# A change to a kernel

A Trainium2 kernel in raw Bass. Each change is traced through the code before it is run; then its result is given, and at the end why.

## The inputs

From the reference program:

~~~python
D_MODEL = 1024
BATCH = 1
SEQ = 512
DEPTH = 1
DEC_BATCH = 1
DEC_SEQ = 32
PAST_LEN = 1024
CHUNK = 64
Q_BLOCK = 128
ML_CHUNK = CHUNK
ML_HEADS = 4
ML_DK = 128
ML_DV = 128
SC_W = 512
CONV_W = 3
DA_HEADS = 4
DA_DQK = 64
DA_DV = 2 * DA_DQK
BR_W = 512
N_BRANCH = 3
D_FF = 2816
EPS = 1e-6
SPLIT_SIZES = (ML_HEADS * ML_DK, ML_HEADS * ML_DK, ML_HEADS * ML_DV, ML_HEADS * ML_DV, ML_HEADS, ML_HEADS,
               SC_W, SC_W, SC_W,
               DA_HEADS * 2 * DA_DQK, DA_HEADS * 2 * DA_DQK, DA_HEADS * DA_DV,
               N_BRANCH * D_MODEL)
IN_WIDTH = sum(SPLIT_SIZES)
kernel_name = "hybrid_mlstm_shortconv_diffattn_stream_step"
_drawn_inputs = setup_inputs
def setup_inputs(seed: int = 0) -> dict:
    key = jax.random.key(seed)
    ks = jax.random.split(key, 24)
    nrm = jax.random.normal
    f = jnp.float32
    return {
        "x_prompt": nrm(ks[0], (BATCH, SEQ, D_MODEL), f),
        "x_sample": nrm(ks[1], (DEC_BATCH, DEC_SEQ, D_MODEL), f),
        "cache_k": nrm(ks[2], (DEPTH, DEC_BATCH, PAST_LEN, DA_HEADS, 2 * DA_DQK), f),
        "cache_v": nrm(ks[3], (DEPTH, DEC_BATCH, PAST_LEN, DA_HEADS, DA_DV), f),
        "state_C": 0.1 * nrm(ks[4], (DEPTH, DEC_BATCH, ML_HEADS, ML_DK, ML_DV), f),
        "state_n": 0.1 * nrm(ks[5], (DEPTH, DEC_BATCH, ML_HEADS, ML_DK), f),
        "state_m": 0.5 * nrm(ks[6], (DEPTH, DEC_BATCH, ML_HEADS), f),
        "state_conv": nrm(ks[7], (DEPTH, DEC_BATCH, CONV_W - 1, SC_W), f),
        "state_ffn": nrm(ks[8], (DEPTH, DEC_BATCH, CONV_W - 1, 2 * D_FF), f),
        "norm1": 1.0 + 0.02 * nrm(ks[9], (DEPTH, D_MODEL), f),
        "w_in": nrm(ks[10], (DEPTH, D_MODEL, IN_WIDTH), f) * D_MODEL ** -0.5,
        "b_if": jnp.stack([0.1 * nrm(ks[11], (DEPTH, ML_HEADS), f),
                           3.0 + 0.1 * nrm(ks[12], (DEPTH, ML_HEADS), f)], axis=1),
        "ml_norm": 1.0 + 0.02 * nrm(ks[13], (DEPTH, ML_HEADS, ML_DV), f),
        "w_sc_conv": nrm(ks[14], (DEPTH, CONV_W, SC_W), f) * CONV_W ** -0.5,
        "da_lambda": 0.1 * nrm(ks[15], (DEPTH, 4, DA_DQK), f),
        "da_norm": 1.0 + 0.02 * nrm(ks[16], (DEPTH, DA_DV), f),
        "w_branch": nrm(ks[17], (DEPTH, N_BRANCH, BR_W, D_MODEL), f) * BR_W ** -0.5,
        "w_out": nrm(ks[18], (DEPTH, D_MODEL, D_MODEL), f) * D_MODEL ** -0.5,
        "norm2": 1.0 + 0.02 * nrm(ks[19], (DEPTH, D_MODEL), f),
        "w_up": nrm(ks[20], (DEPTH, D_MODEL, 2 * D_FF), f) * D_MODEL ** -0.5,
        "w_fconv": nrm(ks[21], (DEPTH, CONV_W, 2 * D_FF), f) * CONV_W ** -0.5,
        "w_down": nrm(ks[22], (DEPTH, D_FF, D_MODEL), f) * D_FF ** -0.5,
        "norm_f": 1.0 + 0.02 * nrm(ks[23], (D_MODEL,), f),
    }
def setup_inputs(seed=0):
    import zlib
    import numpy as np
    out = dict(_drawn_inputs(seed))
    spreads = {}
    factors = {'state_n': 3.988,
     'state_m': 3.271,
     'ml_norm': 8.0,
     'da_norm': 7.165,
     'norm2': 2.753,
     'norm_f': 2.909}
    for name, (base, spread) in spreads.items():
        noise = np.random.default_rng([zlib.crc32(name.encode()), seed]).standard_normal(out[name].shape)
        drawn = base * np.exp(spread * noise) if base else spread * noise
        out[name] = __import__('jax').numpy.asarray(drawn.astype(out[name].dtype))
    for name, factor in factors.items():
        out[name] = (out[name] * factor).astype(out[name].dtype)
    return out
~~~

## The kernel

This version passes the check below. Parts that the changes do not touch are left out, as marked.

~~~python
import concourse.bass as bass
from concourse import mybir
from contextlib import ExitStack
F32 = mybir.dt.float32
F32R = mybir.dt.float32r
ALU = mybir.AluOpType
ACT = mybir.ActivationFunctionType
AX = mybir.AxisListType
P = 128
DM = 1024
KD = DM // P
TP, TS, PAST = 512, 32, 1024
S0 = TP + 4
T = S0 + TS
HALF = T // 2
TILES = [(0, P), (P, P), (2 * P, P), (3 * P, P), (S0, TS)]
H = 4
BW = 512
DFF = 2816
JF = DFF // P
JU = 2 * JF
EPS = 1e-6
LAM_INIT = 0.2
NEG = -1e30
NRAW, NSPLIT = 2, 3
GROUP = KD * P
W_IN_AT = dict(mq=0, mk=512, mv=1024, mo=1536, sb=2056, sc=2568, sx=3080, dq=3592, dk=4104, dv=4616)
GATES_AT, BRANCH_AT = 2048, 5128
ML_ORDER = (4, 0, 1, 2, 3)
def streaming_encoder_step(nc, x_prompt, x_sample, cache_k, cache_v, state_C, state_n, state_m, state_conv,
# ... lines 31 to 34 left out
    ORDER, block_of = [], {}
    def add(kind, *a):
        block_of[(kind, *a)] = len(block_of)
        ORDER.append((kind, a, block_of[(kind, *a)]))
    def unit(kind, *a):
        ORDER.append((kind, a, None))
    add("small")
    for c in range(5):
        add("xT", c)
    add("rstd")
    unit("norm", 0)
    add("if")
    add("mk", 0)
    unit("lam")
    for name, j in [("mk", 1), ("tok", ("mk", 0)), ("mk", 2), ("tok", ("mk", 1)), ("mk", 3),
                    ("tok", ("mk", 2)), ("mq", 0), ("tok", ("mk", 3)), ("mq", 1), ("mq", 2), ("mq", 3),
                    ("mv", 0), ("mv", 1), ("tok", ("mv", 0)), ("mv", 2), ("tok", ("mv", 1)), ("mv", 3),
                    ("tok", ("mv", 2)), ("gtr", 0), ("dk", 0), ("tok", ("mv", 3))]:
        add(name, j)
    ml_fill = [[("dk", 1)], [("tok", ("dk", 0)), ("dk", 2)], [("tok", ("dk", 1)), ("dk", 3)],
               [("tok", ("dk", 2)), ("dv", 0)], [("tok", ("dk", 3)), ("dv", 1)], [("tok", ("dv", 0)), ("dv", 2)],
               [("tok", ("dv", 1)), ("dv", 3)], [("tok", ("dv", 2)), ("dq", 0)], [("tok", ("dv", 3)), ("dq", 1)],
               [("dq", 2)]]
    for u in range(5):
        for stage in range(3):
# ... lines 60 to 95 left out
        add("wo", j)
    unit("norm", 1)
    for j in range(0, JF, 2):
        for part in range(2):
            add("up", j, part)
            add("up", j + 1, part)
    add("state")
    for j in range(KD):
        add("dn", j)
    add("norm", 2)
    for j in range(KD):
        add("yT", j)
    up_index = {a: m for m, a in enumerate(a for kind, a, _ in ORDER if kind == "up")}
    j_of, part_of = [a[0] for a in up_index], [a[1] for a in up_index]
    BY_DVE = {"small", "xT", "tok", "gtr", "sx", "sb", "pr", "wo", "up", "dn", "state"}
    drained, count = {}, {"act": 0, "dve": 0}
    for kind, a, n in ORDER:
# ... lines 113 to 119 left out
        if kind in W_IN_AT or kind == "wo":
# ... lines 121 to 131 left out
    for kind, a, n in ORDER:
# ... lines 133 to 144 left out
    AHEAD = NSPLIT - 1
    tmp_slot, tmp_before, tmp_done, holder = {}, {}, {}, [None, None]
    def tmp_user(key, sem_name, value, slot=None):
        slot = (len(tmp_slot)) % 2 if slot is None else slot
        tmp_slot[key], tmp_before[key], tmp_done[key] = slot, holder[slot], (sem_name, value)
        holder[slot] = (sem_name, value)
    n_yl = 0
    for kind, a, n in ORDER:
        if kind in ("wo", "dn"):
# ... lines 154 to 157 left out
        elif kind in ("mo", "sb"):
# ... lines 159 to 169 left out
    with ctx:
        def sem(name):
            return ctx.enter_context(nc.semaphore(name))
        def up32(n):
            return (n + 31) // 32 * 32
        top = [up32(nc.sbuf_base)]
        def place(name, shape, at=None, dt=F32):
            size = 4
            for n in shape[1:]:
                size *= n
            here = top[0] if at is None else at
            if at is None:
                top[0] += up32(size)
                assert top[0] <= nc.sbuf_top, top[0] - nc.sbuf_top
            return nc.alloc_sbuf_tensor_at(name, shape, dt, offset=here)
        def span(floats):
            at = top[0]
            top[0] += up32(4 * floats)
            return at
        D = ctx.enter_context(nc.psum_tensor("D", [P, 4, 512], F32))
        X = ctx.enter_context(nc.psum_tensor("X", [P, 4, 512], F32))
# ... lines 191 to 194 left out
        H_AT = span(2 * KD * T)
        h_h = place("h_h", [P, KD, T], H_AT, F32R)
        h_l = place("h_l", [P, KD, T], H_AT + 4 * KD * T, F32R)
# ... lines 198 to 220 left out
        M_AT, G_AT, K_AT = span(KD * T), span(KD * T), span(7360)
        Q_AT, DQ_AT, DK_AT, DV_AT, WORK_AT = span(4 * T), span(4 * T), span(4 * T), span(2560), span(2564)
        assert top[0] <= nc.sbuf_top, top[0] - nc.sbuf_top
        END_AT = top[0]
        small_a = place("small_a", [49, P], M_AT)
        small_b = place("small_b", [2 * JU, P], M_AT + 512)
        small_c = place("small_c", [66, 2, P], M_AT + 1024)
# ... lines 228 to 232 left out
        hn_x = place("hn_x", [P, 4, T], Q_AT)
        ssum = {1: place("ssum1", [P, T], DK_AT), 2: place("ssum2", [P, T], H_AT)}
        rstd = [place("rstd0", [P, T], DK_AT)[:], tmp[:, 1, :],
                place("rstd2", [P, T], H_AT + up32(4 * T))[:]]
# ... lines 237 to 264 left out
        A_AT = K_AT + up32(8 * (T + 2)) + 16 * T
# ... lines 266 to 278 left out
        FF_AT = M_AT + 8 * JF * T
# ... lines 280 to 283 left out
        Y_AT = H_AT + 2 * up32(4 * T)
# ... lines 285 to 299 left out
        S = sems
        def wait_drained(eng, n):
            e, v = drained[n]
            eng.wait_ge(S[e + "_drained"], v)
        def wait_tmp_free(eng, key):
            if tmp_before[key]:
                name, v = tmp_before[key]
                eng.wait_ge(S[name], v)
        def tmp_of(key):
            return tmp[:, tmp_slot[key], :]
        def dbuf(n):
            return D[:, 2 * (n % 2):2 * (n % 2) + 2, 0:HALF]
        def two(ap):
            return ap.rearrange("p (a b) -> p a b", a=2)
        def src_tok(name, j):
            return {"mk": mkT[:, j, :], "mv": f_tmp[:, j % 2, :], "dk": dkT[:, j, :], "dv": f_tmp[:, j % 2, :]}[name]
        def raw_view(g):
            item, k0, m, c0 = GROUPS[g]
            slot = raw[:, ITEMS.index(item) % NRAW, :]
            if item[0] == "if":
                return slot[:, 0:KD * 2 * H].rearrange("p (k f) -> p k f", k=KD)
            width = {"pr": 512, "dn": P}.get(item[0], 256)
            kc = {"pr": 4, "dn": 11}.get(item[0], KD)
            return slot[:, 0:kc * width].rearrange("p (k f) -> p k f", k=kc)[:, k0:k0 + m, c0:c0 + P]
        def split_view(w, g):
            m, f = GROUPS[g][2], 36 if GROUPS[g][0][0] == "if" else P
            return w[:, g % NSPLIT, 0:m * f].rearrange("p (k f) -> p k f", k=m)
        def wait_raw(eng, g):
            i = ITEMS.index(GROUPS[g][0])
            eng.wait_ge(raw_in[i % NRAW], 16 * (i // NRAW + 1))
        def wait_split_slot(eng, g):
            if g >= NSPLIT:
                name, v = group_used[g - NSPLIT]
                eng.wait_ge(S[name], v)
        def splits(n):
            return range(first_group[n] + AHEAD, first_group.get(n + 1, len(GROUPS)) + AHEAD)
        block = ctx.enter_context(nc.Block())
        @block.sync
        def _(sp):
            for c in range(4):
                sp.dma_start(x_t[:, c, :], x_prompt[0, P * c:P * c + P, :]).then_inc(x_in[c], 16)
            for i, item in enumerate(ITEMS):
                if i >= NRAW:
                    v = last_group[ITEMS[i - NRAW]] + 1
                    sp.wait_ge(S["wh_ready"], v)
                    sp.wait_ge(S["wl_ready"], v)
                kind = item[0]
                rows, width = slice(0, DM), 256
                if kind == "if":
                    src, at, width = w_in[0], GATES_AT, 2 * H
                elif kind in W_IN_AT:
                    src, at = w_in[0], W_IN_AT[kind] + 256 * item[1]
                elif kind == "gt":
                    src, at = w_in[0], BRANCH_AT + DM * item[1] + 256 * item[2]
                elif kind == "pr":
                    src, at, width, rows = w_branch[0, item[1]], 512 * item[2], 512, slice(0, BW)
                elif kind == "wo":
                    src, at = w_out[0], 256 * item[1]
                elif kind == "up":
                    src, at = w_up[0], DFF * item[1] + 256 * item[2]
                else:
                    src, at, width, rows = w_down[0], P * item[1], P, slice(11 * P * item[2], 11 * P * (item[2] + 1))
                k = (rows.stop - rows.start) // P
                sp.dma_start(raw[:, i % NRAW, 0:k * width].rearrange("p (k f) -> p k f", k=k),
                             src[rows, at:at + width].rearrange("(k p) f -> p k f", p=P))\
                    .then_inc(raw_in[i % NRAW], 16)
            for q in range(4):
                e, v = drained[block_of[("yT", 2 * q + 1)]]
                sp.wait_ge(S[e + "_drained"], v)
                f = slice(256 * q, 256 * q + 256)
                sp.dma_start(y_p[0].rearrange("(c p) f -> p c f", p=P)[:, :, f], yst[:, :, f]).then_inc(S["y_out"], 16)
                sp.dma_start(y_s[0][:, f], yst_s[0:TS, f]).then_inc(S["y_out"], 16)
            sp.wait_ge(S["y_out"], 8 * 16)
            sp.wait_ge(S["out_k"], 32)
            sp.wait_ge(S["out_v"], 32)
            sp.wait_ge(S["out_m"], 32)
            sp.wait_ge(S["out_C"], 64)
            sp.wait_ge(S["state_out"], 64)
        @block.gpsimd
        def _(pool):
            g = nc.gpsimd
            chain = [0]
            def link(ins):
                chain[0] += 1
                ins.then_inc(S["pool_chain"], 1)
                pool.wait_ge(S["pool_chain"], chain[0])
            link(g.memset(ident[:], 0.0))
            g.affine_select(out=ident[:], in_=ident[:], compare_op=ALU.not_equal, fill=1.0, base=0,
                            pattern=[[-1, P]], channel_multiplier=1).then_inc(S["const_ready"], 1)
            g.memset(mean_w[:], 1.0 / DM).then_inc(S["const_ready"], 1)
            g.memset(xT[:, :, TP:S0], 0.0).then_inc(S["const_ready"], 1)
            link(g.memset(causal[:], 0.0))
            g.affine_select(out=causal[:], in_=causal[:], compare_op=ALU.is_ge, fill=NEG, base=0,
                            pattern=[[1, P]], channel_multiplier=-1).then_inc(S["const_ready"], 1)
            g.memset(eps[:], EPS).then_inc(S["const_ready"], 1)
            g.memset(m_half[:], -0.5).then_inc(S["const_ready"], 1)
            g.memset(C_p[:], 0.0).then_inc(S["const_ready"], 1)
            link(g.memset(sel[0:H], 0.0))
            g.affine_select(out=sel[0:H], in_=sel[0:H], compare_op=ALU.not_equal, fill=1.0, base=0,
                            pattern=[[-1, H], [0, P]], channel_multiplier=1).then_inc(S["const_ready"], 1)
            def rstd_small(x, scale, out, done):
                link(g.tensor_scalar(x, x, 1.0 / P, EPS, ALU.mult, ALU.add))
                link(g.tensor_tensor(x, x, m_half[0:x.shape[0], 0:1].to_broadcast(list(x.shape)), ALU.pow))
                g.tensor_tensor(out, x, scale, ALU.mult).then_inc(S[done], 1)
            def low_g(j):
                pool.wait_ge(S["gh_ready"], j + 1)
                g.tensor_tensor(g_l[:, j, :], acc[:, 0, j % 2, :], g_h[:, j, :].bitcast(F32), ALU.subtract)\
                    .then_inc(S["gl_ready"], 1)
            for kind, a, n in ORDER:
# ... lines 409 to 426 left out
                elif kind == "ml" and a[0] == 0:
                    u, c = a[1], ML_ORDER[a[1]]
                    L = TILES[c][1]
                    pool.wait_ge(S["ml_w"], u + 1)
                    if u >= 1:
                        pool.wait_ge(S["ml_num"], u)
                    wait_drained(pool, block_of[("tok", ("mk", 3))])
                    g.tensor_tensor(kw[0:L], mk_tok[0:L, c], w_ml[0:L, :, L - 1:L].to_broadcast([L, H, P]),
                                    ALU.mult).then_inc(S["ml_kw"], 1)
                elif kind == "ml" and a[0] == 1:
                    u, c = a[1], ML_ORDER[a[1]]
                    L = TILES[c][1]
# ... lines 439 to 447 left out
                elif kind == "tok" and a[0] in (("dk", 3), ("dv", 3)):
# ... lines 449 to 451 left out
                    pool.dma_start(op[0, 0].rearrange("(c p) h d -> p c (h d)", p=P), tok[:, 0:4, :])\
                        .then_inc(S[so], 16)
                    pool.dma_start(os[0, 0].rearrange("t h d -> t (h d)"), tok[0:TS, 4, :]).then_inc(S[so], 16)
                elif kind == "gtr":
                    pool.wait_ge(S["rows_dve"], 6)
                    pool.dma_start(p_m[0, 0].unsqueeze(1), row["m"][:, TP - 1:TP],
                                   allow_slow_non_contiguous=True).then_inc(S["out_m"], 16)
                    pool.dma_start(s_m[0, 0].unsqueeze(1), row["m"][:, T - 1:T],
                                   allow_slow_non_contiguous=True).then_inc(S["out_m"], 16)
                elif kind == "sx":
                    j = a[0]
# ... lines 463 to 480 left out
                elif kind == "at" and a[0] == 3:
# ... lines 482 to 490 left out
                    link(g.tensor_copy(yh, src))
                    g.tensor_tensor(yl, src, yh.bitcast(F32), ALU.subtract).then_inc(S["yc_split"], 1)
                elif kind == "at" and a[0] == 0 and a[1] == 1:
                    for y in (yc_h, yc_l):
                        last = g.memset(y[:, :, TP:S0].bitcast(F32), 0.0)
                    last.then_inc(S["yc_spare"], 1)
                elif kind == "norm" and a[0] == 0:
                    for j in range(1, KD, 2):
                        pool.wait_ge(S["hh_act"], j + 1)
                        g.tensor_tensor(h_l[:, j, :], hn_x[:, j % 4, :], h_h[:, j, :].bitcast(F32), ALU.subtract)\
                            .then_inc(S["hl_pool"], 1)
                    g.memset(mv_tok[:, :, :, P:P + 1], 1.0).then_inc(S["const_ready"], 1)
                elif kind == "up":
                    j, part = a
# ... lines 505 to 507 left out
                    wait_drained(pool, n)
                    g.tensor_copy(buf[:, S0:S0 + 2], hist[:, :, jj])
                    g.tensor_copy(ffn_last[:, 0, :, jj], buf[:, TP:TP + 2])
                    g.tensor_copy(ffn_last[:, 1, :, jj], buf[:, T:T + 2]).then_inc(S["hist_ready"], 1)
                    if m >= 1 and part_of[m - 1] == 1:
                        low_g(j_of[m - 1])
                elif kind == "state":
                    low_g(JF - 1)
                    pool.wait_ge(S["cst_ready"], 2)
                    pool.dma_start(p_ffn[0, 0].rearrange("r (j f) -> (r j) f", f=P), fst[0:2 * JU, 0, :])\
                        .then_inc(S["state_out"], 16)
                    pool.dma_start(s_ffn[0, 0].rearrange("r (j f) -> (r j) f", f=P), fst[0:2 * JU, 1, :])\
                        .then_inc(S["state_out"], 16)
                    pool.dma_start(p_conv[0, 0].rearrange("r (j f) -> (r j) f", f=P), cst[0:8, :])\
# ... lines 522 to 525 left out
        def _(act):
            sc = nc.scalar
            chain = [0]
            def link(ins):
                chain[0] += 1
                ins.then_inc(S["act_chain"], 1)
                act.wait_ge(S["act_chain"], chain[0])
            def small(dst, src):
                act.dma_start(dst, src, allow_slow_non_contiguous=True).then_inc(S["small_in"], 16)
            act.dma_start(x_s[0:TS, :], x_sample[0]).then_inc(S["xs_in"], 16)
            rows = lambda ap: ap.rearrange("(j f) -> j f", f=P)
            small(small_a[0:8, :], rows(norm1[0]))
            small(small_a[8:16, :], rows(norm2[0]))
            small(small_a[16:24, :], rows(norm_f))
            small(small_a[24:36, :], w_sc_conv[0].rearrange("t (j f) -> (t j) f", f=P))
            small(small_a[36:44, :], state_conv[0, 0].rearrange("t (j f) -> (t j) f", f=P))
            small(small_a[44:48, :], ml_norm[0])
            small(small_a[48:49, :], da_norm)
            small(small_b[0:2 * JU, :], state_ffn[0, 0].rearrange("t (j f) -> (t j) f", f=P))
            fc = w_fconv[0].rearrange("t (j f) -> (t j) f", f=P)
            small(small_c[0:66, 0, :], fc[0:66, :])
            small(small_c[0:66, 1, :], fc[66:132, :])
            for c, (_, L) in enumerate(TILES):
                act.wait_ge(x_in[c] if c < 4 else S["xs_in"], 16)
                if c >= 1:
                    act.wait_ge(S["sq_x"], c)
                sc.activation(tmp[0:L].rearrange("p a b -> p (a b)")[:, 0:DM], (x_t[:, c, :] if c < 4 else x_s[0:TS, :]),
                              ACT.Square, accum_out=ssx[0:L, c:c + 1]).then_inc(S["sq_x"], 1)
            def late(dst, src):
                act.dma_start(dst, src, allow_slow_non_contiguous=True).then_inc(S["late_in"], 16)
            late(b_i[:], b_if[0, 0].unsqueeze(1))
            late(b_f[:], b_if[0, 1].unsqueeze(1))
# ... lines 558 to 560 left out
            late(C_s[:, :, P:P + 1], state_n[0, 0].rearrange("h d -> d h").unsqueeze(2))
            def split(g):
                wait_raw(act, g)
                wait_split_slot(act, g)
                src, dst = raw_view(g), split_view(w_h, g)
                if GROUPS[g][0][0] == "if":
                    sc.activation(dst[:, :, 0:H], src[:, :, 0:H], ACT.Copy)
                    sc.activation(dst[:, :, 32:36], src[:, :, H:2 * H], ACT.Copy).then_inc(S["wh_ready"], 1)
                else:
                    sc.activation(dst, src, ACT.Copy).then_inc(S["wh_ready"], 1)
            def high_g(j):
                act.wait_ge(S["g_ready"], j + 1)
                sc.activation(g_h[:, j, :], acc[:, 0, j % 2, :], ACT.Copy).then_inc(S["gh_ready"], 1)
            for g in range(AHEAD):
                split(g)
            def square_block(r, j, n):
                wait_drained(act, n)
                wait_tmp_free(act, ("sq", r, j))
                sc.activation(tmp_of(("sq", r, j)), xT[:, j, :], ACT.Square).then_inc(S["sq_done"], 1)
            for kind, a, n in ORDER:
# ... lines 581 to 593 left out
                elif kind == "wo":
                    j = a[0]
                    wait_drained(act, n)
                    sc.activation(h_h[:, j, :], xT[:, j, :], ACT.Copy, scale=vec[:, KD + j:KD + j + 1])\
                        .then_inc(S["hh_act"], 1)
                    square_block(1, j, n)
                elif kind == "dn":
                    square_block(2, a[0], n)
                elif kind == "norm" and a[0] == 0:
                    for j in range(KD):
                        act.wait_ge(S["hn_dve"], j + 1)
                        sc.activation(h_h[:, j, :], hn_x[:, j % 4, :], ACT.Copy).then_inc(S["hh_act"], 1)
                elif kind == "norm":
                    r = a[0]
# ... lines 608 to 615 left out
                        .then_inc(S["rstd_ready" if r == 1 else "act_drained"], 1)
                elif kind == "if":
                    act.wait_ge(S["dense_done"], n + 1)
                    act.wait_ge(S["late_in"], 6 * 16)
                    sc.activation(two(row["ig"]), dbuf(n)[0:H], ACT.Identity, bias=b_i[:])
                    sc.activation(two(row["lf"]), dbuf(n)[32:32 + H], ACT.Copy).then_inc(S["act_drained"], 1)
                    act.wait_ge(S["rows_dve"], 1)
                    link(sc.activation(row["g"], row["lf"], ACT.Abs))
                    link(sc.activation(row["g"], row["g"], ACT.Exp, scale=-1.0))
                    sc.activation(row["g"], row["g"], ACT.Ln, bias=1.0).then_inc(S["rows_act"], 1)
                    act.wait_ge(S["rows_dve"], 7)
                    sc.activation(row["em"], row["m"], ACT.Exp, scale=-1.0)
                    sc.activation(row["inter"][:, 0:P], row["u"][:, 0:P], ACT.Exp)
                    for col, L in TILES[1:4]:
                        sc.activation(row["inter"][:, col:col + L], row["u"][:, col:col + L], ACT.Exp,
                                      bias=row["m"][:, col - 1:col])
                    sc.activation(row["inter"][:, S0:T], row["u"][:, S0:T], ACT.Exp, bias=m_s[:])\
                        .then_inc(S["rows_act"], 1)
                elif kind in ("mk", "mq", "mv", "dk", "dv", "dq", "sc"):
                    j = a[0]
                    act.wait_ge(S["dense_done"], n + 1)
                    if kind in ("mv", "dv"):
                        if (kind, j) == ("mv", 0):
                            wait_drained(act, block_of[("small",)])
                            act.wait_ge(S["lam_dve"], 3)
                        elif j >= 2:
                            act.wait_ge(S["dense_done"], block_of[("tok", (kind, j - 2))] + 1)
                    if (kind, j) in (("dq", 0), ("sc", 0)):
                        act.wait_ge(S["out_C"], 32 if kind == "dq" else 64)
                    dst = {"mk": mkT, "mq": mqT, "dk": dkT, "dq": dqT, "sc": scb}.get(kind)
                    dst = f_tmp[:, j % 2, :] if dst is None else dst[:, j, :]
                    scale = {"mk": P ** -0.5, "dq": 64 ** -0.5}.get(kind, 1.0)
                    sc.activation(two(dst), dbuf(n), ACT.Copy, scale=scale).then_inc(S["act_drained"], 1)
                elif kind == "ml":
                    stage, u = a
# ... lines 651 to 669 left out
                    else:
# ... lines 671 to 675 left out
                        if u == 4:
# ... lines 677 to 680 left out
                            act.wait_ge(S["out_k"], 32)
                            act.wait_ge(S["dense_done"], block_of[("tok", ("dv", 3))] + 1)
                            act.dma_start(cv[:], cache_v[0, 0].rearrange("(b p) h d -> p b (h d)", p=P))\
                                .then_inc(S["cv_in"], 16)
# ... lines 685 to 750 left out
                elif kind == "up":
# ... lines 752 to 759 left out
                    if part == 1:
                        act.wait_ge(S["conv_done"], up_index[(j, 0)] + 1)
                        wait_tmp_free(act, ("up", j))
                        sc.activation(tmp_of(("up", j)), acc[:, 0, j % 2, :], ACT.Tanh, scale=0.5)\
                            .then_inc(S["th_ready"], 1)
                    if m >= 1 and part_of[m - 1] == 1:
                        high_g(j_of[m - 1])
                elif kind == "state":
                    high_g(JF - 1)
                elif kind == "yT":
                    j = a[0]
                    act.wait_ge(S["dense_done"], n + 1)
                    b = 2 * (n % 2)
                    sc.activation(yst[:, :, P * j:P * j + P], D[:, b, :].rearrange("p (c f) -> p c f", c=4), ACT.Copy)
# ... lines 774 to 776 left out
        def _(dve):
            v = nc.vector
            chain = [0]
            def link(ins):
                chain[0] += 1
                ins.then_inc(S["dve_chain"], 1)
                dve.wait_ge(S["dve_chain"], chain[0])
            def split(g):
                wait_raw(dve, g)
                wait_split_slot(dve, g)
                src, hi, lo = raw_view(g), split_view(w_h, g), split_view(w_l, g)
                if GROUPS[g][0][0] == "if":
                    v.memset(hi[:, :, H:32].bitcast(F32), 0.0)
                    v.memset(lo[:, :, H:32].bitcast(F32), 0.0)
                    dve.wait_ge(S["wh_ready"], g + 1)
                    v.tensor_tensor(lo[:, :, 0:H], src[:, :, 0:H], hi[:, :, 0:H].bitcast(F32), ALU.subtract)
                    v.tensor_tensor(lo[:, :, 32:36], src[:, :, H:2 * H], hi[:, :, 32:36].bitcast(F32),
                                    ALU.subtract).then_inc(S["wl_ready"], 1)
                else:
                    dve.wait_ge(S["wh_ready"], g + 1)
                    v.tensor_tensor(lo, src, hi.bitcast(F32), ALU.subtract).then_inc(S["wl_ready"], 1)
            def combine(u, p0, p1):
                s = psum_p[:, u % 2, :]
                dve.wait_ge(S["at_exp"], u + 2)
                if u == 0:
                    dve.wait_ge(S["lam_dve"], 3)
                link(v.reciprocal(rsum[:, u % 4, :], s))
                link(v.scalar_tensor_tensor(out=kap[:], in0=s[:, 0:1], scalar=rsum[:, u % 4, 1:2], in1=neg_lam[:],
                                            op0=ALU.mult, op1=ALU.mult))
                v.scalar_tensor_tensor(out=p0, in0=p1, scalar=kap[:], in1=p0, op0=ALU.mult, op1=ALU.add)\
                    .then_inc(S["at_wd"], 1)
            for g in range(AHEAD):
                split(g)
            for kind, a, n in ORDER:
                b = None if n is None else 2 * (n % 2)
                if n is not None:
                    for g in splits(n):
                        if g < len(GROUPS):
                            split(g)
                if kind == "small":
                    dve.wait_ge(S["dense_done"], n + 1)
                    link(v.tensor_copy(vec[:], D[:, b, 0:49]))
                    link(v.tensor_scalar(vec[:, 44:48], vec[:, 44:48], 0.5, None, ALU.mult))
                    link(v.tensor_scalar(vec[:, 48:49], vec[:, 48:49], 1.0 - LAM_INIT, None, ALU.mult))
                    v.tensor_copy(hist[:].rearrange("p a b -> p (a b)"), D[:, b, 49:49 + 2 * JU])
                    v.tensor_copy(fcw[:].rearrange("p a b -> p (a b)"), D[:, b + 1, 0:3 * JU])\
                        .then_inc(S["dve_drained"], 1)
                    v.memset(rstd[0][:, TP:S0], 0.0)
                elif kind == "lam":
                    dve.wait_ge(S["late_in"], 6 * 16)
                    link(v.tensor_tensor(lam_p[:], lam_t[:, :, 0, :], lam_t[:, :, 1, :], ALU.mult))
                    v.reduce_sum(lam_e[:], lam_p[:], axis=AX.X).then_inc(S["lam_dve"], 2)
                    dve.wait_ge(S["lam_act"], 1)
                    link(v.tensor_scalar(neg_lam[:], lam_e[:, 1:2], -LAM_INIT, None, ALU.add))
                    v.tensor_tensor(neg_lam[:], neg_lam[:], lam_e[:, 0:1], ALU.subtract).then_inc(S["lam_dve"], 1)
                elif kind == "xT":
                    dve.wait_ge(S["dense_done"], n + 1)
                    c, (col, L) = a[0], TILES[a[0]]
                    v.tensor_copy(xT[:, :, col:col + L].rearrange("p (a j) t -> p a j t", a=2),
                                  D[:, b:b + 2, :].rearrange("p a (j t) -> p a j t", j=4)[:, :, :, 0:L])\
                        .then_inc(S["dve_drained"], 1)
                    dve.wait_ge(S["rs_x"], c + 1)
                    v.tensor_scalar(diag[0:L, c, 0:L], ident[0:L, 0:L], ssx[0:L, c:c + 1], None, ALU.mult)\
                        .then_inc(S["diag_ready"], 1)
                elif kind == "norm" and a[0] == 0:
                    wait_drained(dve, block_of[("rstd",)])
                    for j in range(KD):
                        if j >= 4:
                            dve.wait_ge(S["hl_pool" if j % 2 else "hl_dve"], (j - 4) // 2 + 1)
                        v.scalar_tensor_tensor(out=hn_x[:, j % 4, :], in0=xT[:, j, :], scalar=vec[:, j:j + 1],
                                               in1=rstd[0], op0=ALU.mult, op1=ALU.mult).then_inc(S["hn_dve"], 1)
                        if j % 2 == 1:
                            dve.wait_ge(S["hh_act"], j)
                            v.tensor_tensor(h_l[:, j - 1, :], hn_x[:, (j - 1) % 4, :],
                                            h_h[:, j - 1, :].bitcast(F32), ALU.subtract).then_inc(S["hl_dve"], 1)
                elif kind == "norm" and a[0] == 2:
                    wait_drained(dve, n)
                    for j in range(KD):
                        v.scalar_tensor_tensor(out=xT[:, j, :], in0=xT[:, j, :],
                                               scalar=vec[:, 2 * KD + j:2 * KD + j + 1],
                                               in1=rstd[2], op0=ALU.mult, op1=ALU.mult).then_inc(S["y_ready"], 1)
                elif kind == "if":
                    wait_drained(dve, n)
                    v.tensor_scalar(row["lf"], row["lf"], b_f[:], None, ALU.add).then_inc(S["rows_dve"], 1)
                    link(v.memset(row["em"], 1.0))
                    for col, _ in TILES:
                        last = v.memset(row["em"][:, col:col + 1], 0.0)
                    last.then_inc(S["rows_dve"], 1)
                    dve.wait_ge(S["rows_act"], 1)
                    dve.wait_ge(S["rows_dve"], 2)
                    v.scalar_tensor_tensor(out=row["lf"], in0=row["lf"], scalar=0.0, in1=row["g"], op0=ALU.min,
                                           op1=ALU.subtract).then_inc(S["rows_dve"], 1)
                    dve.wait_ge(S["rows_dve"], 3)
                    v.tensor_tensor_scan(row["cum"], row["em"], row["lf"], 0.0, ALU.mult, ALU.add)
                    v.memset(row["m"][:, TP:S0], 0.0)
# ... lines 872 to 876 left out
                    v.tensor_tensor(row["g"], row["ig"], row["cum"], ALU.subtract)
                    v.tensor_tensor(row["u"], row["cum"], row["m"], ALU.subtract).then_inc(S["rows_dve"], 1)
                elif kind == "tok":
                    name, j = a[0]
# ... lines 881 to 887 left out
                    v.tensor_copy(dst[:, 0:4, :], D[:, b, :].rearrange("p (c f) -> p c f", c=4))
                    v.tensor_copy(dst[0:TS, 4, :], D[0:TS, b + 1, 0:P]).then_inc(S["dve_drained"], 1)
                elif kind == "gtr":
                    dve.wait_ge(S["dense_done"], n + 1)
# ... lines 892 to 895 left out
                elif kind == "ml":
# ... lines 897 to 899 left out
                    C = C_p if c < 4 else C_s
# ... lines 901 to 935 left out
                elif kind == "sample":
                    c = a[0]
                    dve.wait_ge(S["at_s"], c + 1)
                    v.tensor_reduce(nmax[:, 0, c:c + 1], X[:].rearrange("p a b -> p (a b)")[:, 0:1056], AX.X, ALU.max,
                                    negate=True).then_inc(S["at_mx"], 1)
                    if c == 1:
                        combine(0, prob[:, 0, :], prob[:, 1, :])
# ... lines 943 to 1006 left out
                elif kind in ("wo", "dn"):
# ... lines 1008 to 1010 left out
                    if kind == "wo":
                        for j in {0: [], KD - 1: [KD - 2, KD - 1]}.get(a[0], [a[0] - 1]):
                            dve.wait_ge(S["hh_act"], KD + j + 1)
                            v.scalar_tensor_tensor(out=h_l[:, j, :], in0=xT[:, j, :], scalar=vec[:, KD + j:KD + j + 1],
                                                   in1=h_h[:, j, :].bitcast(F32), op0=ALU.mult, op1=ALU.subtract)\
                                .then_inc(S["hl_dve"], 1)
                elif kind == "up":
                    j, part = a
# ... lines 1019 to 1050 left out
        def _(pe):
# ... lines 1052 to 1069 left out
            def wait_h(r):
                def wait(k):
                    if r == 0:
                        pe.wait_ge(S[("hl_dve", "hl_pool")[k % 2]], k // 2 + 1)
                    else:
                        if k == KD - 2:
                            pe.wait_ge(S["sq_added"], KD)
                            mean_square(1, X, 0).then_inc(S["norm_mm"], 1)
                        pe.wait_ge(S["hl_dve"], KD // 2 + k + 1)
                return wait
            def mean_square(r, out, b):
                for half in range(2):
                    last = t.matmul(out[:, b + half, 0:HALF], mean_w[:], ssum[r][:, HALF * half:HALF * half + HALF],
                                    start=True, stop=True)
                return last
            for kind, a, n in ORDER:
                if n is not None and n >= 2:
                    wait_drained(pe, n - 2)
                b = None if n is None else 2 * (n % 2)
                if kind == "small":
                    pe.wait_ge(S["const_ready"], 8)
                    pe.wait_ge(S["small_in"], 10 * 16)
                    t.transpose(D[:, b, 0:49], small_a[0:49, :], ident[0:49, 0:49])
                    t.transpose(D[:, b, 49:49 + 2 * JU], small_b[0:2 * JU, :], ident[0:2 * JU, 0:2 * JU])
                    t.transpose(D[:, b + 1, 0:66], small_c[0:66, 0, :], ident[0:66, 0:66])
                    t.transpose(D[:, b + 1, 66:132], small_c[0:66, 1, :], ident[0:66, 0:66])\
                        .then_inc(S["dense_done"], 1)
                elif kind == "xT":
                    c, L = a[0], TILES[a[0]][1]
                    pe.wait_ge(x_in[c] if c < 4 else S["xs_in"], 16)
                    src = x_t[:, c, :] if c < 4 else x_s[0:TS, :]
                    for j in range(KD):
                        last = t.transpose(D[:, b + j // 4, P * (j % 4):P * (j % 4) + L], src[:, P * j:P * j + P],
                                           ident[0:L, 0:L])
                    last.then_inc(S["dense_done"], 1)
                elif kind == "rstd":
# ... lines 1106 to 1114 left out
                elif kind == "if":
                    product(n, h_h, h_l, wait_h(0))
                elif kind in W_IN_AT or kind == "gt":
                    product(n, h_h, h_l)
# ... lines 1119 to 1127 left out
                elif kind == "wo":
                    product(n, mg_h, mg_l, (lambda k: pe.wait_ge(S["merged_split"], k + 1)) if a[0] == 0 else None)
                elif kind == "up":
                    product(n, h_h, h_l, wait_h(1) if a == (0, 0) else None)
                elif kind == "dn":
                    product(n, g_h, g_l, (lambda k: pe.wait_ge(S["gl_ready"], k + 1)) if a[0] == 0 else None)
                elif kind == "tok":
                    name, j = a[0]
                    src = src_tok(name, j)
                    wait_drained(pe, block_of[(name, j)])
                    for c in range(4):
                        t.transpose(D[:, b, P * c:P * c + P], src[:, P * c:P * c + P], ident[:])
                    t.transpose(D[0:TS, b + 1, 0:P], src[:, S0:T], ident[:]).then_inc(S["dense_done"], 1)
                elif kind == "gtr":
                    pe.wait_ge(S["rows_act"], 2)
# ... lines 1143 to 1146 left out
                elif kind == "ml":
# ... lines 1148 to 1150 left out
                    C = C_p if c < 4 else C_s
                    hs = range(H)
                    if stage == 0:
                        if u == 0:
                            wait_drained(pe, block_of[("mq", 3)])
                        else:
                            pe.wait_ge(S["ml_c"], u)
# ... lines 1158 to 1170 left out
                    elif stage == 1:
# ... lines 1172 to 1176 left out
                        if u == 0:
                            wait_drained(pe, block_of[("tok", ("mv", 3))])
                            pe.wait_ge(S["const_ready"], 9)
                        for h in hs:
                            o = X[0:L, h // 2, 129 * (h % 2):129 * (h % 2) + 129]
# ... lines 1182 to 1223 left out
                elif kind == "at":
# ... lines 1225 to 1252 left out
                    elif stage == 2:
                        pe.wait_ge(S["at_wt"], u + 1)
                        if u == 0:
                            pe.wait_ge(S["cv_in"], 16)
                            wait_drained(pe, block_of[("tok", ("dv", 3))])
                            for hh in range(H):
                                o = X[TS * hh:TS * hh + TS, 3, 0:P]
# ... lines 1260 to 1274 left out
                elif kind == "state":
                    pe.wait_ge(S["hist_ready"], JU)
                    for s in range(2):
                        t.transpose(D[0:2 * JU, b, P * s:P * s + P], ffn_last[:, s].rearrange("p r j -> p (r j)"),
# ... lines 1279 to 1281 left out
                elif kind == "yT":
                    j = a[0]
                    pe.wait_ge(S["y_ready"], j + 1)
                    for c in range(4):
                        t.transpose(D[:, b, P * c:P * c + P], xT[:, j, P * c:P * c + P], ident[:])
                    t.transpose(D[0:TS, b + 1, 0:P], xT[:, j, S0:T], ident[:]).then_inc(S["dense_done"], 1)
_INS = ["x_prompt", "x_sample", "cache_k", "cache_v", "state_C", "state_n", "state_m", "state_conv", "state_ffn",
        "norm1", "w_in", "b_if", "ml_norm", "w_sc_conv", "da_lambda", "da_norm", "w_branch", "w_out", "norm2",
        "w_up", "w_fconv", "w_down", "norm_f"]
_OUTS = [(1, TP, DM), (1, TS, DM),
# ... lines 1292 to 1295 left out
def kernel(**inputs):
# ... lines 1297 to 1301 left out
    for name in _INS:
        a = _np.ascontiguousarray(inputs[name])
        arrays[f"in_{name}"] = a
        args.append(nc.dram_tensor(f"in_{name}", a.shape, mybir.dt.from_np(a.dtype), kind="ExternalInput").ap())
    for i, shape in enumerate(_OUTS):
        args.append(nc.dram_tensor(f"out_{i}", shape, F32, kind="ExternalOutput").ap())
# ... lines 1308 to 1311 left out
~~~

## The check

Each version is built for the chip and then run in the instruction-level simulator with its race detector on. The run must end, and the outputs must be finite and agree with the reference within bounds. A version can fail by a data race, a semaphore race, a deadlock, NaN or inf, wrong values, a read of memory that it has not written, or a refusal by the build. The simulator fills memory that was never written with NaN and refuses most reads of bytes that still belong to an earlier tile.

## Change 1, to the kernel above

~~~diff
--- before.py
+++ after.py
@@ -38,19 +38,19 @@
         ORDER.append((kind, a, block_of[(kind, *a)]))
     def unit(kind, *a):
         ORDER.append((kind, a, None))
-    add("small")
     for c in range(5):
         add("xT", c)
+    add("small")
     add("rstd")
     unit("norm", 0)
     add("if")
     add("mk", 0)
     unit("lam")
     for name, j in [("mk", 1), ("tok", ("mk", 0)), ("mk", 2), ("tok", ("mk", 1)), ("mk", 3),
-                    ("tok", ("mk", 2)), ("mq", 0), ("tok", ("mk", 3)), ("mq", 1), ("mq", 2), ("mq", 3),
-                    ("mv", 0), ("mv", 1), ("tok", ("mv", 0)), ("mv", 2), ("tok", ("mv", 1)), ("mv", 3),
+                    ("tok", ("mk", 2)), ("mq", 0), ("tok", ("mk", 3)), ("rows", 0), ("mq", 1), ("rows", 1), ("mq", 2),
+                    ("mq", 3), ("rows", 2), ("mv", 0), ("mv", 1), ("tok", ("mv", 0)), ("mv", 2), ("tok", ("mv", 1)), ("mv", 3),
                     ("tok", ("mv", 2)), ("gtr", 0), ("dk", 0), ("tok", ("mv", 3))]:
-        add(name, j)
+        (unit if name == "rows" else add)(name, j)
     ml_fill = [[("dk", 1)], [("tok", ("dk", 0)), ("dk", 2)], [("tok", ("dk", 1)), ("dk", 3)],
                [("tok", ("dk", 2)), ("dv", 0)], [("tok", ("dk", 3)), ("dv", 1)], [("tok", ("dv", 0)), ("dv", 2)],
                [("tok", ("dv", 1)), ("dv", 3)], [("tok", ("dv", 2)), ("dq", 0)], [("tok", ("dv", 3)), ("dq", 1)],
@@ -99,9 +99,10 @@
         for part in range(2):
             add("up", j, part)
             add("up", j + 1, part)
-    add("state")
     for j in range(KD):
         add("dn", j)
+        if j == 1:
+            add("state")
     add("norm", 2)
     for j in range(KD):
         add("yT", j)
@@ -338,7 +339,22 @@
         def _(sp):
             for c in range(4):
                 sp.dma_start(x_t[:, c, :], x_prompt[0, P * c:P * c + P, :]).then_inc(x_in[c], 16)
+            def small(dst, src):
+                sp.dma_start(dst, src).then_inc(S["small_in"], 16)
+            blocks = lambda ap: ap.rearrange("(j f) -> j f", f=P)
             for i, item in enumerate(ITEMS):
+                if i == 1:
+                    small(small_a[0:8, :], blocks(norm1[0]))
+                    small(small_a[8:16, :], blocks(norm2[0]))
+                    small(small_a[16:24, :], blocks(norm_f))
+                    small(small_a[24:36, :], w_sc_conv[0].rearrange("t (j f) -> (t j) f", f=P))
+                    small(small_a[36:44, :], state_conv[0, 0].rearrange("t (j f) -> (t j) f", f=P))
+                    small(small_a[44:48, :], ml_norm[0])
+                    small(small_a[48:49, :], da_norm)
+                    small(small_b[0:2 * JU, :], state_ffn[0, 0].rearrange("t (j f) -> (t j) f", f=P))
+                    fc = w_fconv[0].rearrange("t (j f) -> (t j) f", f=P)
+                    small(small_c[0:66, 0, :], fc[0:66, :])
+                    small(small_c[0:66, 1, :], fc[66:132, :])
                 if i >= NRAW:
                     v = last_group[ITEMS[i - NRAW]] + 1
                     sp.wait_ge(S["wh_ready"], v)
@@ -530,21 +546,7 @@
                 chain[0] += 1
                 ins.then_inc(S["act_chain"], 1)
                 act.wait_ge(S["act_chain"], chain[0])
-            def small(dst, src):
-                act.dma_start(dst, src, allow_slow_non_contiguous=True).then_inc(S["small_in"], 16)
             act.dma_start(x_s[0:TS, :], x_sample[0]).then_inc(S["xs_in"], 16)
-            rows = lambda ap: ap.rearrange("(j f) -> j f", f=P)
-            small(small_a[0:8, :], rows(norm1[0]))
-            small(small_a[8:16, :], rows(norm2[0]))
-            small(small_a[16:24, :], rows(norm_f))
-            small(small_a[24:36, :], w_sc_conv[0].rearrange("t (j f) -> (t j) f", f=P))
-            small(small_a[36:44, :], state_conv[0, 0].rearrange("t (j f) -> (t j) f", f=P))
-            small(small_a[44:48, :], ml_norm[0])
-            small(small_a[48:49, :], da_norm)
-            small(small_b[0:2 * JU, :], state_ffn[0, 0].rearrange("t (j f) -> (t j) f", f=P))
-            fc = w_fconv[0].rearrange("t (j f) -> (t j) f", f=P)
-            small(small_c[0:66, 0, :], fc[0:66, :])
-            small(small_c[0:66, 1, :], fc[66:132, :])
             for c, (_, L) in enumerate(TILES):
                 act.wait_ge(x_in[c] if c < 4 else S["xs_in"], 16)
                 if c >= 1:
@@ -619,10 +621,12 @@
                     act.wait_ge(S["late_in"], 6 * 16)
                     sc.activation(two(row["ig"]), dbuf(n)[0:H], ACT.Identity, bias=b_i[:])
                     sc.activation(two(row["lf"]), dbuf(n)[32:32 + H], ACT.Copy).then_inc(S["act_drained"], 1)
+                elif kind == "rows" and a[0] == 0:
                     act.wait_ge(S["rows_dve"], 1)
                     link(sc.activation(row["g"], row["lf"], ACT.Abs))
                     link(sc.activation(row["g"], row["g"], ACT.Exp, scale=-1.0))
                     sc.activation(row["g"], row["g"], ACT.Ln, bias=1.0).then_inc(S["rows_act"], 1)
+                elif kind == "rows" and a[0] == 2:
                     act.wait_ge(S["rows_dve"], 7)
                     sc.activation(row["em"], row["m"], ACT.Exp, scale=-1.0)
                     sc.activation(row["inter"][:, 0:P], row["u"][:, 0:P], ACT.Exp)
@@ -805,8 +809,6 @@
                                             op0=ALU.mult, op1=ALU.mult))
                 v.scalar_tensor_tensor(out=p0, in0=p1, scalar=kap[:], in1=p0, op0=ALU.mult, op1=ALU.add)\
                     .then_inc(S["at_wd"], 1)
-            for g in range(AHEAD):
-                split(g)
             for kind, a, n in ORDER:
                 b = None if n is None else 2 * (n % 2)
                 if n is not None:
@@ -838,17 +840,23 @@
                     dve.wait_ge(S["rs_x"], c + 1)
                     v.tensor_scalar(diag[0:L, c, 0:L], ident[0:L, 0:L], ssx[0:L, c:c + 1], None, ALU.mult)\
                         .then_inc(S["diag_ready"], 1)
+                elif kind == "rstd":
+                    for g in range(AHEAD):
+                        split(g)
                 elif kind == "norm" and a[0] == 0:
                     wait_drained(dve, block_of[("rstd",)])
+                    def low(j):
+                        dve.wait_ge(S["hh_act"], j + 1)
+                        v.tensor_tensor(h_l[:, j, :], hn_x[:, j % 4, :], h_h[:, j, :].bitcast(F32), ALU.subtract)\
+                            .then_inc(S["hl_dve"], 1)
                     for j in range(KD):
                         if j >= 4:
                             dve.wait_ge(S["hl_pool" if j % 2 else "hl_dve"], (j - 4) // 2 + 1)
                         v.scalar_tensor_tensor(out=hn_x[:, j % 4, :], in0=xT[:, j, :], scalar=vec[:, j:j + 1],
                                                in1=rstd[0], op0=ALU.mult, op1=ALU.mult).then_inc(S["hn_dve"], 1)
-                        if j % 2 == 1:
-                            dve.wait_ge(S["hh_act"], j)
-                            v.tensor_tensor(h_l[:, j - 1, :], hn_x[:, (j - 1) % 4, :],
-                                            h_h[:, j - 1, :].bitcast(F32), ALU.subtract).then_inc(S["hl_dve"], 1)
+                        if j % 2 == 0 and j >= 2:
+                            low(j - 2)
+                    low(KD - 2)
                 elif kind == "norm" and a[0] == 2:
                     wait_drained(dve, n)
                     for j in range(KD):
@@ -862,6 +870,7 @@
                     for col, _ in TILES:
                         last = v.memset(row["em"][:, col:col + 1], 0.0)
                     last.then_inc(S["rows_dve"], 1)
+                elif kind == "rows" and a[0] == 1:
                     dve.wait_ge(S["rows_act"], 1)
                     dve.wait_ge(S["rows_dve"], 2)
                     v.scalar_tensor_tensor(out=row["lf"], in0=row["lf"], scalar=0.0, in1=row["g"], op0=ALU.min,
~~~

### Trace

1. The hunks, in order.
   - ORDER: `small` moves behind the five `xT`, so `xT` takes n 0..4 and `small` n 5; `rstd` stays 6. This touches the D halves and `drained`.
   - New units `rows` 0, 1, 2 stand among the mq blocks, after mq 0, mq 1 and mq 3.
   - `state` moves from before `dn` 0 to after `dn` 1.
   - Ten `small` loads move from the ACT queue to SP, at i == 1 of the item loop (`small_in`; small_a, small_b, small_c).
   - ACT's `if` work is cut into `rows` 0 and 2 (`rows_act`, `rows_dve`).
   - DVE's two opening splits move to `rstd` (`wl_ready`, w_l).
   - DVE's `norm` 0 lows run one trip later (`hl_dve`, hn_x ring of 4).
   - DVE's second part of `if` becomes `rows` 1.

2. The small loads. SP issues norm1, norm2, norm_f, w_sc_conv, state_conv, ml_norm, da_norm, state_ffn and two fc pieces: 10 loads, 160 counts, against `pe.wait_ge(S["small_in"], 10 * 16)`. At i == 1 no `i >= NRAW` wait has been met, so nothing holds them. `sp.dma_start(dst, src)` drops the non-contiguous permission; each source has rows of 128 adjacent floats, so the last dim is contiguous. `rows` is renamed `blocks`, which leaves the later `rows = slice` alone. Closed.

3. `small` at n = 5. PE waits for the drain of n = 3 (`xT` 3) and uses D banks 2 and 3; that drain is DVE's copy out of the same half. `rstd` at n = 6 waits for n = 4. `vec` is first read in `norm` 0, and its three writes are each followed by `link`. Closed for D and `vec`.

4. The last line of DVE's `small` is `v.memset(rstd[0][:, TP:S0], 0.0)`, without an increment. `norm` 0 reads `in1=rstd[0]` over all T columns. What orders the two? Before the change, later DVE instructions incremented `diag_ready`, so if the left-out `rstd` lines on PE wait for that, the later `wait_drained` of `rstd` covers the memset. Now all five `diag_ready` increments precede it, and so does `dve_drained` of `small`. After it come only the splits with `wl_ready`, and no printed wait returns that to DVE before the read.

5. How heavy is step 4? The Trainium skill's page on the Vector engine says that the DRAIN does not make a same-engine read-after-write safe, and that one intervening DVE op removed the stale read in measurement. Here split(0) and split(1) lie between. The passing code waits on DVE's own `lam_dve` in `combine`, long after the write, which suggests explicit ordering is wanted. The finding is a possible race; the left-out PE and ACT lines of `rstd` and the detector's treatment of an in-order queue decide it.

6. Moved splits. At `rstd`, g = 0 and 1 are below NSPLIT = 3, so `wait_split_slot` passes. ACT still makes w_h for them before its loop. PE's first product is `if` at n = 7, later than DVE's `rstd`. SP's item 2 waits on `wl_ready`, but items 0 and 1 are already issued. Does the loop's `splits(n)` come to g = 2 before 0 and 1? For n up to 6 no group is consumed, so the range runs from 2 to 2 and is empty, assuming the left-out table follows its use. Closed.

7. The `norm` 0 ring.
   - j = 0, 1: write slots 0, 1.
   - j = 2: write slot 2, then `low(0)` waits `hh_act` >= 1, giving `hl_dve` = 1.
   - j = 4: waits `hl_dve` >= 1, writes slot 0, then `low(2)` gives 2.
   - j = 5: waits `hl_pool` >= 1; the pool's j = 1 needs `hh_act` 2, which ACT reaches from `hn_dve` 2.
   - j = 6: waits `hl_dve` >= 2, writes slot 2, `low(4)` gives 3.
   - j = 7: then `low(6)` gives 4.
   PE asks `hl_dve` up to 4. No cycle, and no slot is overwritten early. Closed.

8. The rows units. ACT at `rows` 0 waits `rows_dve` >= 1, incremented in DVE's `if`, which needs the `if` drain already made by ACT. DVE at `rows` 1 waits `rows_act` >= 1, produced at `rows` 0. ACT at `rows` 2 waits `rows_dve` >= 7, produced by `rows` 1; between them DVE has the mq splits, which need ACT's w_h and come in ORDER. `gtr` follows all three, so its `rows_act` 2 and `rows_dve` 6 are reachable. The increments keep their order. Closed for the printed lines.

9. Moving `state`. Besides transposing history, it finishes the last FFN block: ACT has `elif kind == "state": high_g(JF - 1)` and Pool begins with `low_g(JF - 1)`. Is g block 21 made anywhere else? The up order for a pair is (j,0), (j+1,0), (j,1), (j+1,1). The last is m = 43, (21,1). At m = 43, `high_g(j_of[m - 1])` handles m - 1 = 42, which is (20,1), so j = 20. Pool's `low_g` likewise stops at 20. Block 21 is left to `state` alone.

10. Who needs block 21? PE at `dn` 0 uses `lambda k: pe.wait_ge(S["gl_ready"], k + 1)` over g_h and g_l. K spans D_FF = 2816 = 22 * 128, so the last k is 21 and the wait is for `gl_ready` 22. `product` is left out; the callback takes k and the operands have 22 blocks, so its k = 21 call belongs to the sum of `dn` 0.

11. Can ACT reach `high_g(21)` first? ACT's order is now `up` (21,1), `dn` 0, `dn` 1, `state`. At `dn` 0 it runs `square_block(2, a[0], n)`, whose first line is `wait_drained(act, n)`. `dn` is in `BY_DVE`, so that drain is DVE's, after the result of PE's `dn` 0 product.
    - ACT, `dn` 0: waits for DVE's drain of `dn` 0.
    - DVE, `dn` 0: needs PE's finished product.
    - PE, `dn` 0, k = 21: waits `gl_ready` 22, with 21 available.
    - Pool: `low_g(21)` waits `gh_ready` >= 22.
    - `gh_ready` 22 is incremented only by ACT's `state`, two ORDER entries behind its present wait.
    The cycle closes in program order on ACT, whatever the timing. In the old order `state` preceded `dn` 0 on ACT and Pool, so the cycle was absent.

12. Other parts of the moved `state`: PE's `hist_ready` wait for JU = 44 is met after the ups, and the D half follows the new n. These lines are not reached.

13. Weighing. The unsignalled memset of step 4 comes earlier in the run but is only a possible report, with other DVE work between write and read. The wait cycle of step 11 holds on every schedule: ACT, DVE, PE and Pool stop at `dn` 0, with `gh_ready` and `gl_ready` at 21. The forecast is a hang there, with a data race at `rstd[0]` as the alternative.

Verdict before the run: it deadlocks (chance of passing: 3 in 100).

### Result

The version failed with a data race.

~~~text
RaceCondition: Single-core race (core 0)
READ(ident_56) without proper synchronization with prior op WRITE(ident_56) which is Pool instruction #7, but this READ is only synchronized with Pool instructions through #4.
Prior Instruction I-422 :  PL TensorScalarAffineSelect out=[dt.float32@ident_56_set:[[128, 128], [1, 128]]] in=[R[Pool_val_1065353216_423], dt.float32@ident_56_set:[[128, 128], [1, 128]]] base=0 pattern=[[-1, 128]] channel_multiplier=1 compare_op=AluOpType.not_equal fill_value=nan  update:S[const_ready]++1
Current Instruction I-4190 :  PE Matmult wait:S[x_in0]>=16 out=[dt.float32@D_set:[[2048, 128], [1, 128]]] in=[dt.float32@ident_56_set:[[128, 128], [1, 128]], dt.float32@x_t_89_set:[[4096, 128], [1, 128]]] start_tensor_calc=True stop_tensor_calc=True is_transpose=True tile_size=(128, 128) tile_position=(0, 0) 
~~~

## Trying a fix

The message says that PE's I-4190, an `xT` transpose waiting only for `x_in0` >= 16, reads `ident`; Pool instruction #7, the `affine_select` that increments `const_ready`, wrote it, and the read is synchronized only through Pool #4. PE's printed wait for `const_ready` 8 stands in `small`, which moving `add("small")` put behind all `xT`. The wait must precede the first transpose; in `xT` 0 it covers every later one. The same move leaves the `rstd[0]` memset unsignalled (step 4): `link` orders it before `norm` 0. Steps 9 to 11 rightly found that `dn` 0 waits for g block 21, made under `state`. Making that block after the last `up` on ACT and Pool frees it while `state` stays after `dn` 1.

~~~diff
--- before.py
+++ after.py
@@ -528,6 +528,7 @@
                     if m >= 1 and part_of[m - 1] == 1:
                         low_g(j_of[m - 1])
+                    if (j, part) == (JF - 1, 1):
+                        low_g(JF - 1)
                 elif kind == "state":
-                    low_g(JF - 1)
                     pool.wait_ge(S["cst_ready"], 2)
                     pool.dma_start(p_ffn[0, 0].rearrange("r (j f) -> (r j) f", f=P), fst[0:2 * JU, 0, :])\
@@ -769,6 +770,6 @@
                     if m >= 1 and part_of[m - 1] == 1:
                         high_g(j_of[m - 1])
-                elif kind == "state":
-                    high_g(JF - 1)
+                    if (j, part) == (JF - 1, 1):
+                        high_g(JF - 1)
                 elif kind == "yT":
                     j = a[0]
@@ -824,5 +825,5 @@
                     v.tensor_copy(fcw[:].rearrange("p a b -> p (a b)"), D[:, b + 1, 0:3 * JU])\
                         .then_inc(S["dve_drained"], 1)
-                    v.memset(rstd[0][:, TP:S0], 0.0)
+                    link(v.memset(rstd[0][:, TP:S0], 0.0))
                 elif kind == "lam":
                     dve.wait_ge(S["late_in"], 6 * 16)
@@ -1106,4 +1107,6 @@
                 elif kind == "xT":
                     c, L = a[0], TILES[a[0]][1]
+                    if c == 0:
+                        pe.wait_ge(S["const_ready"], 8)
                     pe.wait_ge(x_in[c] if c < 4 else S["xs_in"], 16)
                     src = x_t[:, c, :] if c < 4 else x_s[0:TS, :]
~~~

Eight `const_ready` increments come from Pool's opening code, which waits for nothing of PE, so the new wait ends and orders `ident` before every transpose. `link` adds one `dve_chain` count and its own wait. Block 21 keeps its place before `dn` 0 on ACT and Pool. The main risk is that DVE's left-out lines signal `g_ready` 22 under `state`, which would leave the hang; a signal in the last `up` is likelier. Left-out `rstd` lines are a smaller risk. Chance of passing: 66 in 100.

The patched version passed the check.

The run bears out the cure: `xT` 0 now waits for Pool's constants, all eight though its transposes need only `ident`, and no hang followed, so the left-out lines do not hold `g_ready` 22 back until `state`. Not run on a chip. The `rstd[0]` memset never had an increment of its own; the move put it behind all five `diag_ready` increments. `link` and the block 21 hunks were not tested alone.

## Why change 1 failed

Engines run in parallel and only semaphores order them, as the Trainium skill's architecture page states; it calls unsynchronised access to one memory a real hazard. Before the change, PE met the constants wait in `small`, its first block, so every later transpose inherited it. Input-row DMAs say nothing of Pool. The result on a chip could be wrong too: a transpose with an unfinished identity can give a wrong `xT`.

The trace in hindsight. Step 3 fell short, though what it states is true. It followed `small` to n = 5 and ended "Closed for D and `vec`", checking banks and drains but not the waits that travel with the moved block. Listing `ident`'s first reader in the new order would have shown the missing one; step 1 does not mention `const_ready` either.

Steps 9 to 11 hold on the printed lines: `high_g(JF - 1)` was stranded behind `dn` 0. `product` is left out, and no run met the cycle. The race stopped the run first, so the forecast of step 13, a hang with `rstd[0]` as the only alternative, was wrong: the trace had not found the race on `ident`. The patched version makes block 21 before `dn` 0 and ran to its end.

The memset of steps 4 and 5 stayed only a possible race: the patched version orders it with `link`.

To carry over. When a block moves later in a shared order list, list every wait inside its branch on each engine, and find which newly earlier block relied on it; a one-time constants wait must be met no later than the first read that relies on it in the new order.
